# A change to a kernel

A Trainium2 kernel in raw Bass. Each change is traced through the code before it is run; then its result is given, and at the end why.

## The inputs

From the reference program:

~~~python
D_MODEL = 1024
BATCH = 1
SEQ = 256
DEPTH = 2
EPS = 1e-6
ROPE_THETA = 10000.0
D_FF = 2816
CONV_K = 4
BLOCK = 128
D_MIX = 2 * D_MODEL
SSD_WIDTH = D_MIX // 2
SSD_HEAD_DIM = 64
SSD_HEADS = SSD_WIDTH // SSD_HEAD_DIM
SSD_GROUPS = 2
SSD_STATE = 128
SSD_CONV_DIM = SSD_WIDTH + 2 * SSD_GROUPS * SSD_STATE
SSD_CHUNK = 128
ML_WIDTH = D_MIX - SSD_WIDTH
ML_HEADS = 4
ML_V_DIM = ML_WIDTH // ML_HEADS
ML_QK_DIM = ML_V_DIM // 2
ML_CHUNK = 128
HY_SPLITS = (SSD_WIDTH, SSD_CONV_DIM, SSD_HEADS, ML_HEADS * ML_QK_DIM, ML_HEADS * ML_QK_DIM,
             ML_WIDTH, ML_WIDTH, ML_HEADS, ML_HEADS)
HY_IN = sum(HY_SPLITS)
ATT_HEAD_DIM = 64
ATT_HEADS = D_MODEL // ATT_HEAD_DIM
IDX_HEADS = ATT_HEADS // 2
IDX_DIM = ATT_HEAD_DIM
TOPK_MAX = 256
SA_SPLITS = (ATT_HEADS * ATT_HEAD_DIM, ATT_HEAD_DIM, ATT_HEAD_DIM, IDX_HEADS * IDX_DIM, IDX_DIM, IDX_HEADS)
SA_IN = sum(SA_SPLITS)
N_EVEN = (DEPTH + 1) // 2
N_ODD = DEPTH // 2
GRID_W = 64
NA_HEADS = 8
NA_HEAD_DIM = 64
def setup_inputs(seed=0):
    out = dict(first_inputs(seed))
    for name, value in second_inputs(seed + 1).items():
        if name != "x":
            out[name + "_2"] = value
    return out
def setup_inputs(seed=0):
    import zlib
    import numpy as np
    out = dict(_drawn_inputs(seed))
    spreads = {}
    factors = {'hy_conv_b': 2.89,
     'hy_d_skip': 3.611,
     'hy_igate_bias': 64.0,
     'hy_mlstm_norm': 3.438,
     'sa_q_norm': 8.0,
     'sa_k_norm': 8.0,
     'na_q_norm_2': 8.0,
     'na_k_norm_2': 8.0,
     'na_rpb_2': 5.971,
     'gla_gf_up_2': 2.669,
     'gla_gf_bias_2': 22.546,
     'gla_gb_bias_2': 43.04,
     'gla_out_norm_2': 3.886,
     'mla_cq_norm_2': 8.0,
     'mla_ckv_norm_2': 8.0,
     'mla_q_norm_2': 8.0,
     'mla_k_norm_2': 8.0,
     'ffn2_norm_2': 2.696,
     'gla_gb_up_2': 8.0}
    for name, (base, spread) in spreads.items():
        noise = np.random.default_rng([zlib.crc32(name.encode()), seed]).standard_normal(out[name].shape)
        drawn = base * np.exp(spread * noise) if base else spread * noise
        out[name] = __import__('jax').numpy.asarray(drawn.astype(out[name].dtype))
    for name, factor in factors.items():
        out[name] = (out[name] * factor).astype(out[name].dtype)
    return out
~~~

## The kernel

This version passes the check below. Parts that the changes do not touch are left out, as marked.

~~~python
from contextlib import ExitStack
import concourse.bass as bass
import numpy as np
from concourse import mybir
F32 = mybir.dt.float32
F32R = mybir.dt.float32r
BF16 = mybir.dt.bfloat16
I32 = mybir.dt.int32
ALU = mybir.AluOpType
ACT = mybir.ActivationFunctionType
AX = mybir.AxisListType
P = 128
S = 256
TT = S // P
D = 1024
KD = D // P
FF = 2816
# ... lines 18 to 21 left out
SLOTS = 4
LEAD = 3
SLOT = 2048
COLS = 256
CHUNKS = FF // COLS
FF_K = FF // P
DOWN_KS = ((0, 8), (8, 16), (16, FF_K))
# ... lines 29 to 51 left out
SA_TILES = (4, 5, 6, 0, 1, 2, 3)
SA_W = [min(COLS, SA_IN - i * COLS) for i in SA_TILES]
# ... lines 54 to 77 left out
C_ID, C_CAUS_T, C_INV = 0, 128, 256
# ... lines 79 to 83 left out
FFN_PIECES = [SLOT] * FFN_UP + [COLS * (k1 - k0) for _ in range(4) for k0, k1 in DOWN_KS]
MIXER_PIECES = [[SLOT] * (6 + 4 + 12 + 8), [KD * w for w in SA_W] + [SLOT] * 4]
MIXER_PIECES += [[(k1 - k0) * 2 * Z_HALF for k0, k1 in Z_FIRST_KS] + [SLOT] * 2 + [2 * MLA_H * MLA_QK] + [SLOT] * 11
                 + [SLOT] * (3 * (4 + 2) + 4)] * 2
STAGES = 3 * len(MIXER_PIECES)
# ... lines 89 to 132 left out
        self.see, self.banks, self.piece = Tally(), Banks(), 0
# ... lines 134 to 139 left out
def two_blocks(nc, A, out):
    with ExitStack() as ctx:
# ... lines 142 to 145 left out
        xT = sb("xT", [P, KD, S])
        hT = sb("hT", [P, 2, KD, S], F32R)
        with ExitStack() as m:
            raw = sb("raw", [P, SLOTS, SLOT], where=m)
        part_lo = sb("part_lo", [P, SLOTS, SLOT], F32R)
        part_hi = sb("part_hi", [P, SLOTS, SLOT], F32R)
# ... lines 152 to 181 left out
        x_tok = squares[:, :].rearrange("p (a d) -> p a d", a=TT)
        gdec = sb("gdec", [P, 2, 2, 4])
        heads4 = sb("heads4", [ML_H, 1])
        acc = ctx.enter_context(nc.psum_tensor("acc", [P, 4, 512], F32))
        bank = ctx.enter_context(nc.psum_tensor("bank", [P, 4, 512], F32))
# ... lines 187 to 194 left out
        with ExitStack() as m:
            ff = sb("ff", [P, 2, FF_K, S], F32R, where=m)
# ... lines 197 to 288 left out
        raw_in = [sem(f"raw_in{i}") for i in range(SLOTS)]
# ... lines 290 to 293 left out
        piece_done = sem("piece_done")
# ... lines 295 to 318 left out
        out_done = sem("out_done")
# ... lines 320 to 322 left out
        down_low, down_added, first_full, first_ready = (
            sem("down_low_rows"), sem("down_added"), sem("last_pair_first_full"), sem("last_pair_first_ready"))
        out_full = sem("out_full")
        acc_full, acc_taken = sem("acc_full"), sem("acc_taken")
        x_ready, hT_hi, hT_ready = sem("x_ready"), sem("hT_hi"), sem("hT_ready")
# ... lines 328 to 339 left out
        x_token = sem("x_token")
# ... lines 341 to 346 left out
        steps = {n: sem(f"{n}_step") for n in ("pe", "act", "dve", "pool", "sp")}
        ident = const[:, C_ID:C_ID + P]
# ... lines 349 to 376 left out
        def load(t, src):
# ... lines 378 to 381 left out
            dst = raw[:, n % SLOTS, 0:k * src.shape[2]].rearrange("p (k c) -> p k c", k=k)
            t.e.dma_start(dst, src).then_inc(raw_in[n % SLOTS], 16)
# ... lines 384 to 391 left out
        def split_hi(t, n):
            if n < len(PIECES):
                size = PIECES[n]
                t.e.wait_ge(raw_in[n % SLOTS], 16 * (n // SLOTS + 1))
                t.e.activation(part_hi[:, n % SLOTS, 0:size], raw[:, n % SLOTS, 0:size], ACT.Copy).then_inc(hi_ready, 1)
        def split_lo(t, n):
            if n < len(PIECES):
                size = PIECES[n]
                t.e.wait_ge(hi_ready, n + 1)
                t.e.tensor_tensor(part_lo[:, n % SLOTS, 0:size], raw[:, n % SLOTS, 0:size],
                                  part_hi[:, n % SLOTS, 0:size].bitcast(F32), ALU.subtract).then_inc(lo_ready, 1)
# ... lines 403 to 408 left out
        def through(t):
            return SLOTS + t.piece
        def arrived(t):
# ... lines 412 to 414 left out
            return n % SLOTS
        def slot_cols(s, part, w=COLS):
            return parts[part][:, s, 0:KD * w].rearrange("p (k c) -> p k c", k=KD)
# ... lines 418 to 435 left out
        def ffn_sync(t, wg, wu, wd):
# ... lines 437 to 447 left out
            for b in range(4):
                for k0, k1 in DOWN_KS:
                    load(t, down[:, k0:k1, b * COLS:(b + 1) * COLS])
        def up_banks(c, which):
            return (acc if c % 2 else bank)[:, 2 * which:2 * which + 2, :]
        def high_of(banks):
            return banks[:, :, 0:S]
        def low_of(banks):
            return banks[:, :, S:2 * S]
        def down_banks(b):
# ... lines 458 to 473 stand in the diff
            def narrow(f, ks):
                for k in ks:
                    if f == 0:
                        hi_k(k)
                    pe.matmul(up_banks(0, 0)[:, f, 0:S], slot_cols(s, 1)[:, k, f * P:(f + 1) * P], hT[:, 0, k, :],
                              start=(k == 0), stop=False, skip_group_check=True)
            def both(f, ks):
                for k in ks:
                    if f == 0:
                        both_k(k)
                    mm = pe.matmul(up_banks(0, 0)[:, f, :].rearrange("p (h s) -> p h s", h=2),
                                   slot_cols(s, 0)[:, k, f * P:(f + 1) * P], hT[:, :, k, :], start=False,
                                   stop=(k == KD - 1), skip_group_check=True)
                return mm
            for f in range(2):
                narrow(f, range(0, KD - 2))
                both(f, range(0, KD - 2))
            for k in (KD - 2, KD - 1):
                for f in range(2):
                    narrow(f, (k,))
# ... lines 494 to 496 left out
        def ffn_up_opening(t, hi_k, both_k):
            pe = t.e
            for g in range(2):
                ks = range(g * KD // 2, (g + 1) * KD // 2)
# ... lines 501 to 504 left out
                for f in range(2):
                    for k in ks:
                        if f == 0:
                            hi_k(k)
                        pe.matmul(up_banks(0, 0)[:, f, 0:S], slot_cols(0, 1)[:, k, f * P:(f + 1) * P], hT[:, 0, k, :],
                                  start=(k == 0), stop=False, skip_group_check=True)
                for k in ks:
                    both_k(k)
                    for f in range(2):
                        mm = pe.matmul(up_banks(0, 0)[:, f, :].rearrange("p (h s) -> p h s", h=2),
                                       slot_cols(0, 0)[:, k, f * P:(f + 1) * P], hT[:, :, k, :], start=False,
                                       stop=(k == KD - 1), skip_group_check=True)
            mm.then_inc(piece_done, 1)
        def down_tile(pe, rows_hl, moving, d, first, last, passes=PASSES):
            for g, w in passes:
                mm = pe.matmul(acc[:, d // 2, (d % 2) * S:(d % 2 + 1) * S], rows_hl(w)[:, d * P:(d + 1) * P], moving(g),
# ... lines 521 to 538 stand in the diff
            all_taken(t)
            if k == 0:
                ffn_up_opening(t, *hT_waits(t))
            else:
                ffn_up_first(t, arrived(t), *hT_waits(t))
            ffn_up(t, 0, arrived(t), 1, between=lambda: root_col_tensor(t, acc[:, 3, :]))
            done = CHUNKS * k
            for c in range(1, CHUNKS):
                for which in range(2):
                    s = arrived(t)
                    if c == 1 and which == 0:
                        pe.wait_ge(acc_taken, 4 * t.acc_uses)
                    if c == 1 and which == 1:
# ... lines 552 to 555 left out
                    if c > 1:
                        pe.wait_ge(up_out if which else gate_out, done + c - 1)
                    if c == 2 and which == 1:
                        pe.wait_ge(root_row_ready, t.roots)
                    ffn_up(t, c, s, which)
            last_of_acc, last_of_bank = done + CHUNKS - 1, done + CHUNKS
            room = ((gate_out, last_of_acc), (gate_out, last_of_bank), (up_out, last_of_bank), (up_out, last_of_acc))
            for b in range(4):
                for j, (k0, k1) in enumerate(DOWN_KS):
                    s = arrived(t)
                    if j == 0:
                        pe.wait_ge(*room[b])
# ... lines 568 to 584 stand in the diff
            for c in range(CHUNKS):
                n = CHUNKS * k + c
                v = silu_gate[:, c % 2, :]
                act.wait_ge(piece_done, SLOTS + p + 2 * c + 1)
                if c:
                    act.wait_ge(gate_out, n)
                else:
                    act.wait_ge(sums_ready, 3 * (k // 2) + 2 * (k % 2) + 1)
                act.activation(low_rows[:, 0, :, :], low_of(up_banks(c, 0)), ACT.Copy).then_inc(gate_low, 1)
# ... lines 594 to 597 left out
                act.wait_ge(piece_done, SLOTS + p + 2 * c + 2)
                if c:
                    act.wait_ge(up_out, n)
                act.activation(low_rows[:, 1, :, :], low_of(up_banks(c, 1)), ACT.Copy).then_inc(up_low, 1)
# ... lines 602 to 612 left out
                act.activation(ff[:, 0, 2 * c:2 * c + 2, :], v.rearrange("p (f s) -> p f s", f=2), ACT.Copy)\
# ... lines 614 to 616 left out
        def ffn_down_scalar(t, at):
            act = t.e
            def high(k):
                act.activation(hT[:, 0, k, :], xT[:, k, :], ACT.Copy, scale=gain[:, at + k:at + k + 1]).then_inc(hT_hi, 1)
            def low_out(f0, f1):
                act.activation(down_rows[:, f0:f1, :], low_of(down_banks(b))[:, f0:f1, :], ACT.Copy).then_inc(down_low, 1)
            for b in range(4):
                next_hi(t)
                next_hi(t)
                if at is None and b:
                    x_out_scalar(t, b - 1)
                if b < 3:
                    act.wait_ge(piece_done, SLOTS + t.piece + 1)
                    low_out(0, 2)
                    next_hi(t)
                    act.wait_ge(x_ready, t.see(x_ready))
                    if at is not None:
# ... lines 634 to 646 stand in the diff
                if at is not None:
                    act.activation(square_rows[:, b, :, :], xT[:, 2 * b:2 * b + 2, :], ACT.Square).then_inc(x_squares, 1)
            next_hi(t)
# ... lines 650 to 658 stand in the diff
            for c in range(CHUNKS):
                n = CHUNKS * k + c
                v = silu_gate[:, c % 2, :].rearrange("p (f s) -> p f s", f=2)
                dve.wait_ge(piece_done, SLOTS + p + 2 * c + 1)
                dve.wait_ge(gate_low, n + 1)
                dve.tensor_tensor(v, high_of(up_banks(c, 0)), low_rows[:, 0, :, :], ALU.add).then_inc(gate_out, 1)
                if c == 0:
                    next_lo(t)
# ... lines 667 to 671 left out
                dve.wait_ge(piece_done, SLOTS + p + 2 * c + 2)
                dve.wait_ge(up_low, n + 1)
                dve.tensor_tensor(up_rows, high_of(up_banks(c, 1)), low_rows[:, 1, :, :], ALU.add).then_inc(up_out, 1)
# ... lines 675 to 687 left out
                dve.tensor_tensor(ff[:, 1, 2 * c:2 * c + 2, :], v, ff[:, 0, 2 * c:2 * c + 2, :].bitcast(F32), ALU.subtract)\
                    .then_inc(gated_ready, 1)
                if c == 1 and k == 0:
                    setup_vector(t)
        def ffn_down_vector(t, at):
            dve = t.e
            def added(k0, k1, sig):
                v, f0, f1 = xT[:, k0:k1, :], k0 % 2, k0 % 2 + k1 - k0
                dve.wait_ge(down_low, t.see(down_low))
                dve.scalar_tensor_tensor(v, high_of(down_banks(b))[:, f0:f1, :], 0.5, v, ALU.mult, ALU.add)\
                    .then_inc(down_added, 1)
# ... lines 699 to 704 stand in the diff
                                         hT[:, 0, k, :].bitcast(F32), ALU.mult, ALU.subtract).then_inc(hT_ready, 1)
            for b in range(4):
                next_lo(t)
                next_lo(t)
                if b < 3:
                    dve.wait_ge(piece_done, SLOTS + t.piece + 1)
                    added(2 * b, 2 * b + 2, x_ready)
                    next_lo(t)
                    if at is not None:
                        low(2 * b)
# ... lines 715 to 725 stand in the diff
                    dve.wait_ge(x_squares, t.see(x_squares))
                    if b:
                        t.link(dve.tensor_tensor(square_rows[:, 0, :, :], square_rows[:, 0, :, :], square_rows[:, b, :, :],
                                                 ALU.add))
            if at is not None:
                dve.tensor_tensor(sums[:, :], squares[:, 0:S], squares[:, S:2 * S], ALU.add).then_inc(sums_ready, 1)
            next_lo(t)
        def acc_is_free(t):
# ... lines 734 to 745 left out
        def root_row_tensor(t, out):
            pe = t.e
            pe.wait_ge(root_col_ready, t.see(root_col_ready))
            for a in range(TT):
                mm = pe.matmul(out[:, a * P:(a + 1) * P], root_col[:, a:a + 1].to_broadcast([P, P]), ident,
# ... lines 751 to 753 left out
        def pre_scalar(t, at):
            act = t.e
            for b in range(4):
                act.wait_ge(x_ready, t.see(x_ready))
                for k in (2 * b, 2 * b + 1):
                    act.activation(hT[:, 0, k, :], xT[:, k, :], ACT.Copy, scale=gain[:, at + k:at + k + 1])\
                        .then_inc(hT_hi, 1)
            act.activation(squares[:, :], xT[:, :, :].rearrange("p k s -> p (k s)"), ACT.Square).then_inc(x_squares, 1)
# ... lines 762 to 768 left out
        def acc_filled(t, b, all_told=False):
            if b < 3 or all_told:
                t.e.wait_ge(acc_full, t.see(acc_full))
            else:
                t.e.wait_ge(piece_done, SLOTS + t.piece + 2)
        def add_vector(t, b, scale):
            dve = t.e
            acc_filled(t, b, scale is None)
            v = xT[:, 2 * b:2 * b + 2, :]
# ... lines 778 to 781 left out
            ins.then_inc(x_ready, 1)
            dve.wait_ge(x_ready, t.see(x_ready))
            dve.sem_inc(acc_taken, 1)
            t.see(acc_taken)
        def pre_vector(t, at, scale):
# ... lines 787 to 789 left out
            def low(b):
                dve.wait_ge(hT_hi, t.see(hT_hi, 2))
                for k in (2 * b, 2 * b + 1):
                    dve.scalar_tensor_tensor(hT[:, 1, k, :], xT[:, k, :], gain[:, at + k:at + k + 1],
                                             hT[:, 0, k, :].bitcast(F32), ALU.mult, ALU.subtract).then_inc(hT_ready, 1)
# ... lines 795 to 868 left out
        def flip_tensor(t, src, n, rows_out=P, order=None):
            pe, out = t.e, []
            pe.wait_ge(flip_src, t.see(flip_src))
            for k0 in range(0, n, 2):
                b = claim(t)
                out.append((taken[b], t.banks.uses[b]))
                for k in range(k0, min(k0 + 2, n)):
                    for a in range(TT):
                        o = (k - k0) * S + a * P
                        mm = pe.transpose(bank[0:rows_out, b, o:o + P], src(k, a), ident if order is None else order)
                mm.then_inc(full[b], 1)
            return out
        def flip_out(t, dst, n, scale, rows_out, mine):
            for k0 in range(0, n, 2):
# ... lines 883 to 886 left out
                ks = range(k0, min(k0 + 2, n))
                if not callable(scale):
                    parts = [(dst[0:rows_out, k0:k0 + len(ks), :],
                              bank[0:rows_out, b, 0:len(ks) * S].rearrange("p (k s) -> p k s", s=S), scale)]
                else:
                    parts = [(dst[0:rows_out, k, :], bank[0:rows_out, b, (k - k0) * S:(k - k0 + 1) * S], scale(k))
                             for k in ks]
# ... lines 894 to 939 left out
        def project_tensor(t, widths, feature_major=False, h_waits=None, root=False):
            pe = t.e
            for i, w in enumerate(widths):
                s = arrived(t)
                b = claim(t, by_piece=True)
                def product(a, k, p, q, first, last, both=False):
                    if feature_major:
                        return pe.matmul(bank[:, b, a * S:(a + 1) * S], slot_cols(s, q)[:, k, a * P:(a + 1) * P],
                                         hT[:, p, k, :], start=first, stop=last)
                    return pe.matmul(bank[:, b, a * COLS:a * COLS + w], hT[:, p, k, a * P:(a + 1) * P],
                                     slot_cols(s, q, w)[:, k, :], start=first, stop=last, skip_group_check=both)
                if h_waits:
                    for ks in (range(KD - 1), range(KD - 1, KD)):
                        for a in range(2):
                            for k in ks:
# ... lines 955 to 958 left out
                            for k in ks:
# ... lines 960 to 982 left out
        def pair_tensor(t, pair, g, s=None, parts=range(TT)):
# ... lines 984 to 986 left out
            for a in parts:
                for k in range(4):
                    for p, q in PASSES:
                        mm = pe.matmul(bank_of(pair[a]), hT[:, p, 4 * g + k, a * P:(a + 1) * P],
# ... lines 991 to 996 left out
        def pair_scalar(t, pair, dst, done, func=ACT.Copy, scale=root_col):
            for a in range(TT):
                if a == 0:
                    t.e.wait_ge(full[pair[0]], t.banks.filled[pair[0]])
                else:
                    t.e.wait_ge(piece_done, SLOTS + done)
# ... lines 1003 to 1070 left out
        def out_piece(t, actT, k0, first=False, last=False):
            pe = t.e
            s = arrived(t)
            for d in range(KD):
                for k in (k0, k0 + 1):
                    mm = down_tile(pe, lambda w: slot_rows(s, w)[:, k - k0, :], lambda g: actT[:, g, k, :], d,
                                   first and k == k0, last and k != k0)
# ... lines 1078 to 1080 left out
        def hybrid_tensor(t):
# ... lines 1082 to 1087 left out
            def gates(ks, passes):
                for k in ks:
                    for p, q in passes:
                        (low_k if q else hi_k)(k)
                        mm = pe.matmul(bank[0:GATES, b, 0:S], w_gates_s[:, p, k, :], hT[:, q, k, :],
# ... lines 1093 to 1109 left out
            for h in range(2):
                pe.wait_ge(hy_xs, h + 1)
                for c in range(TT):
                    b = claim(t)
                    for k in range(4):
                        mm = pe.transpose(bank[:, b, k * P:(k + 1) * P], conv[:, 4 * h + k, c * P:(c + 1) * P], ident)
                    mm.then_inc(full[b], 1)
            b = claim(t)
            for g in range(SSD_G):
                mm = pe.transpose(bank[:, b, g * P:(g + 1) * P], conv[:, 8 + g, 0:P], ident)
# ... lines 1120 to 1131 left out
            def spread(n, h):
                b = claim(t)
                for j in range(2):
                    pe.matmul(bank[:, b, j * S:(j + 1) * S], picks[:, h + j:h + j + 1].to_broadcast([P, P]),
                              split_rows[:, n, :], start=(j == 0), stop=False, skip_group_check=True)
                pe.matmul(bank_of(b).rearrange("p (k n) -> p k n", k=4), hy_ident[:, :], masks, start=False, stop=True,
                          skip_group_check=True).then_inc(full[b], 1)
# ... lines 1139 to 1192 left out
            for h in range(ML_H):
                mm = pe.transpose(bank[:, b, h * P:(h + 1) * P], mk[:, h, 0:P], ident)
# ... lines 1195 to 1240 left out
            def flip(src, made, ks=range(0, 8, 2)):
                written = []
                for k0 in ks:
                    made(k0)
                    b = claim(t)
                    for k in (k0, k0 + 1):
                        for a in range(TT):
                            o = (k - k0) * S + a * P
                            mm = pe.transpose(bank[:, b, o:o + P], src(k, a), ident)
# ... lines 1250 to 1257 left out
            for k0 in range(0, 8, 2):
                pe.wait_ge(*y_made[k0 // 2])
                out_piece(t, yT, k0, first=(k0 == 0))
# ... lines 1261 to 1263 left out
            for k0 in range(0, 8, 2):
                pe.wait_ge(*h_made[k0 // 2])
                out_piece(t, hT, k0, last=(k0 == 6))
        def hybrid_scalar(t):
# ... lines 1268 to 1293 left out
            def v_out(dst):
                b = t.banks.take(by_piece=True)
                act.wait_ge(piece_done, SLOTS + t.piece + 1)
# ... lines 1297 to 1407 left out
        def hybrid_vector(t):
# ... lines 1409 to 1423 left out
            def xbc_out(i, b, piece):
                dve.wait_ge(piece_done, SLOTS + piece)
# ... lines 1426 to 1437 left out
            first = []
# ... lines 1439 to 1563 left out
            k1 = qk_bank()
# ... lines 1565 to 1831 left out
        def sparse_scalar(t):
            act = t.e
            tiles = [sa[:, :, i * COLS:i * COLS + w] for i, w in zip(SA_TILES, SA_W)]
# ... lines 1835 to 1837 left out
            def out_of(j, b=None):
# ... lines 1839 to 1841 left out
                act.wait_ge(piece_done, SLOTS + n0 + j + 1)
# ... lines 1843 to 1863 left out
            first = out_of(3)
# ... lines 1865 to 1867 left out
            act.wait_ge(*first)
# ... lines 1869 to 1877 left out
            squares_of(tiles[4], 4).then_inc(squares_ready, 1)
# ... lines 1879 to 1893 left out
            squares_of(tiles[5], 0).then_inc(sa_late_squares, 1)
# ... lines 1895 to 1914 left out
            for j in range(1, SA_H // 2 + 2):
# ... lines 1916 to 1919 left out
                if j == 1:
                    act.wait_ge(*last)
                    squares_of(tiles[6], 4).then_inc(sa_late_squares, 1)
# ... lines 1923 to 1925 left out
                if j > 1:
                    act.wait_ge(sa_value, j - 1)
                    act.activation(hT[:, 0, j - 2, :], bank[:, value_bank, 0:S], ACT.Copy).then_inc(sa_out_hi, 1)
# ... lines 1929 to 1942 left out
        def sparse_vector(t):
# ... lines 1944 to 1997 left out
            first = head_views(sa, 0, 8)
# ... lines 1999 to 2135 left out
        def branch_tensor(t, k0, second_half=None):
# ... lines 2137 to 2201 left out
        def na_tensor(t, l, pair):
# ... lines 2203 to 2234 left out
            for i in range(NA_H + 3):
# ... lines 2236 to 2246 left out
                if i >= 4 and i % 2 == 0:
# ... lines 2248 to 2251 left out
                    for st in range(TT):
                        for h in (h0, h0 + 1):
                            r = lo(h)
                            mm = pe.matmul(acc[r:r + 64, 3, 0:S], z[:, st, Z_NV + h * 64:Z_NV + (h + 1) * 64],
                                           soft_pT[:, h % 2, st * S:(st + 1) * S], start=(st == 0), stop=(st == TT - 1),
                                           skip_group_check=True)
# ... lines 2258 to 2385 left out
        def gla_tensor(t, l):
# ... lines 2387 to 2416 left out
            for parity in range(2):
                b = claim(t)
                r = 64 * parity
                for j in range(2):
                    h = 2 * j + parity
                    for a in range(TT):
                        o = (j * TT + a) * P
                        pe.matmul(bank[:, b, o:o + P], a_in[:, h, a, :], z[:, a, Z_GV + h * P:Z_GV + (h + 1) * P],
                                  start=True, stop=False, skip_group_check=True)
                        for d, c in (((0, 1), (1, 0), (1, 1)), ((0, 2), (0, 3), (1, 2)))[a]:
                            n = c - 1 if d == 0 else 2 - c
                            mm = pe.matmul(bank[64 * (c % 2):64 * (c % 2) + 64, b, o:o + P],
                                           ep[r:r + 64, d, j, c * 64:(c + 1) * 64], gst[r:r + 64, d, j, n, :],
                                           start=False, stop=False, skip_group_check=True)
# ... lines 2431 to 2462 left out
        def gla_vector(t, l):
# ... lines 2464 to 2466 left out
            for d in range(2):
# ... lines 2468 to 2470 left out
                for n in range(3):
                    c = n if d == 0 else 3 - n
                    for j in range(2):
                        o = (2 * j + n // 2) * P
                        added = bank[:, of_half[c % 2], o:o + P]
                        if n == 0:
                            ins = dve.tensor_copy(gst[:, d, j, 0, :], added)
                        else:
                            ins = dve.scalar_tensor_tensor(gst[:, d, j, n, :], gst[:, d, j, n - 1, :],
                                                           gdec[:, d, j, c:c + 1], added, ALU.mult, ALU.add)
# ... lines 2481 to 2515 left out
        def mla_tensor(t, l, go_made):
# ... lines 2517 to 2530 left out
            for i in range(MLA_H + 3):
                if i < MLA_H and i % 2 == 0:
                    pair = []
                    for h in (i, i + 1):
                        b = claim(t)
                        pair.append(b)
                        for a in range(TT):
                            pe.matmul(bank[:, b, a * S:(a + 1) * S], lqT[:, h, a * P:(a + 1) * P], lkT[:, h, :],
                                      start=(a == 0), stop=False, skip_group_check=True)
                    for a in range(TT):
                        for h, b in zip((i, i + 1), pair):
                            r = 64 * (h % 2)
                            mm = pe.matmul(bank[:, b, a * S:(a + 1) * S], lqrT[r:r + 64, h // 2, a * P:(a + 1) * P],
                                           lkrT[r:r + 64, h // 2, :], start=False, stop=True, skip_group_check=True)
# ... lines 2545 to 2548 left out
                if 0 <= h < MLA_H:
                    pe.wait_ge(mla_norm, MLA_H * l + h + 1)
                    b = claim(t)
                    for st in range(TT):
                        for a in range(TT):
                            o = st * S + a * P
                            mm = pe.transpose(bank[:, b, o:o + P], soft[:, h % 3, a, st * P:(st + 1) * P], ident)
# ... lines 2556 to 2570 left out
        def mla_scalar(t, l):
            act = t.e
            pair = None
            def fill(i):
# ... lines 2575 to 2579 left out
                elif i < 5:
# ... lines 2581 to 2654 left out
        def triple_tensor(t, l):
# ... lines 2656 to 2659 left out
            first = [claim(t, by_piece=(j == 3)) for j in range(4)]
            for n, (k0, k1) in enumerate(Z_FIRST_KS):
                s = arrived(t)
                for j, b in enumerate(first):
                    a, c = j // 2, j % 2 * Z_HALF
                    for k in range(k0, k1):
                        for p, q in PASSES:
                            if j == 0:
                                (low_k if p else hi_k)(k)
                            mm = pe.matmul(bank[:, b, 0:Z_HALF], hT[:, p, k, a * P:(a + 1) * P],
                                           slot_part(s, q, k1 - k0, 2 * Z_HALF)[:, k - k0, c:c + Z_HALF],
                                           start=(k == 0 and p + q == 0), stop=(k == KD - 1 and p == 1))
                    if k1 == KD and j < 3:
# ... lines 2673 to 2679 left out
            for b in first:
# ... lines 2681 to 2684 left out
            for d in range(2):
                for a in range(TT):
                    mm = pe.transpose(acc[0:16, 1, d * S + a * P:d * S + (a + 1) * P],
                                      z[:, a, Z_GL + 16 * d:Z_GL + 16 * d + 16], ident)
# ... lines 2689 to 2697 left out
            for i, n in enumerate((3, 4)):
# ... lines 2699 to 2736 left out
            def flip_mix(half):
                pe.wait_ge(mix_ready, t.see(mix_ready))
                for k0 in (4 * half, 4 * half + 2):
                    b = claim(t)
                    for k in (k0, k0 + 1):
                        for a in range(TT):
                            mm = pe.transpose(bank[:, b, (k - k0) * S + a * P:(k - k0) * S + (a + 1) * P],
                                              mix[:, a, k * P:(k + 1) * P], ident)
                    mm.then_inc(full[b], 1)
                    banks.append(evicted(t, b))
            def out_tile(s, d, k, passes=PASSES):
                return down_tile(pe, lambda w: slot_rows(s, w)[:, k % 2, :], lambda g: hT[:, g, k, :], d, k == 0,
# ... lines 2749 to 2778 left out
        def triple_scalar(t, l):
            act = t.e
            first = [t.banks.take(by_piece=(j == 3)) for j in range(4)]
# ... lines 2782 to 2784 left out
            for j, b in enumerate(first):
# ... lines 2786 to 2788 left out
                else:
                    act.wait_ge(piece_done, SLOTS + t.piece + 1)
                act.activation(z[:, a, o:o + Z_HALF], bank[:, b, 0:Z_HALF], ACT.Copy, scale=root_col[:, a:a + 1])\
                    .then_inc(taken[b], 1)
            for b in first:
# ... lines 2794 to 2812 left out
            for i, n in enumerate((3, 4)):
# ... lines 2814 to 2873 left out
            for k0 in range(0, KD, 2):
# ... lines 2875 to 2877 left out
                act.activation(hT[:, 0, k0:k0 + 2, :], halves(b), ACT.Copy, scale=0.5).then_inc(mix_hi, 1)
# ... lines 2879 to 2882 left out
        def triple_vector(t, l):
# ... lines 2884 to 2908 left out
            for at, table in zip((R_MQ, R_MK), tables):
                lo, hi = (rows[:, at + P + n:at + P + n + 32].unsqueeze(1).to_broadcast([P, TT, 32]) for n in (0, 32))
                for n, (c, g) in enumerate(((cos, lo), (sin, hi), (sin, lo), (cos, hi))):
# ... lines 2912 to 2936 left out
            def turn(lo, hi, table, out_lo, out_hi, tmp):
                for n, v in enumerate((lo, hi, lo, hi)):
# ... lines 2939 to 2989 left out
            for k0 in range(0, KD, 2):
# ... lines 2991 to 2995 left out
                dve.scalar_tensor_tensor(hT[:, 1, k0:k0 + 2, :], halves(b), 0.5, hT[:, 0, k0:k0 + 2, :].bitcast(F32),
# ... lines 2997 to 3019 left out
        def setup_vector(t):
# ... lines 3021 to 3024 left out
            dve.tensor_copy(hy_ident[:, :], ident)
# ... lines 3026 to 3045 left out
        block = ctx.enter_context(nc.Block())
        @block.sync
        def _(sp):
            t = Thread(sp, steps["sp"])
            for half in range(2):
                c = slice(half * 512, (half + 1) * 512)
                sp.dma_start(x_tok[:, :, c], A["x"][0].rearrange("(a p) d -> p a d", p=P)[:, :, c]).then_inc(x_in[half], 16)
            for n in range(4):
# ... lines 3054 to 3064 stand in the diff
            smalls.append((dst, src))
        at = 0
        for name in ("ffn_norm", "mix_norm", "ffn1_norm_2", "mix_norm_2", "ffn2_norm_2"):
            v = A[name].rearrange("l i (k p) -> (l i k) p", p=P) if len(A[name].shape) == 3 else \
                A[name].rearrange("l (k p) -> (l k) p", p=P)
            small(gain_rows[at:at + v.shape[0], 0, :], v)
            at += v.shape[0]
        at = 0
# ... lines 3073 to 3101 left out
        def _(act):
            t = Thread(act, steps["act"])
            act.dma_start(ident, A["constants"][:, 0:P]).then_inc(ident_in, 16)
# ... lines 3105 to 3108 left out
            for b in range(4):
                act.wait_ge(x_ready, t.see(x_ready))
                for k in (2 * b, 2 * b + 1):
                    act.activation(hT[:, 0, k, :], xT[:, k, :], ACT.Copy, scale=gain[:, k:k + 1]).then_inc(hT_hi, 1)
# ... lines 3113 to 3115 left out
            act.activation(squares[:, :], xT[:, :, :].rearrange("p k s -> p (k s)"), ACT.Square).then_inc(x_squares, 1)
# ... lines 3117 to 3125 left out
        def _(pool):
# ... lines 3127 to 3134 left out
            pool.wait_ge(piece_done, SLOTS + len(FFN_PIECES) + len(MIXER_PIECES[0]) - 7)
# ... lines 3136 to 3138 left out
            def layer_rows(l):
                for d, v in enumerate((A["gla_gf_bias_2"], A["gla_gb_bias_2"])):
# ... lines 3141 to 3143 left out
                for d, v in enumerate((A["gla_gf_up_2"], A["gla_gb_up_2"])):
# ... lines 3145 to 3147 left out
            def pieces_through(n):
                return SLOTS + sum(len(FFN_PIECES) + len(m) for m in MIXER_PIECES[:n + 1]) + n * len(FFN_PIECES)
# ... lines 3150 to 3186 left out
        def _(dve):
# ... lines 3188 to 3199 left out
            def low_part(k):
                if k % 2 == 0:
                    dve.wait_ge(hT_hi, t.see(hT_hi, 2))
                dve.scalar_tensor_tensor(hT[:, 1, k, :], xT[:, k, :], gain[:, k:k + 1], hT[:, 0, k, :].bitcast(F32),
# ... lines 3204 to 3229 left out
        def _(pe):
            t = Thread(pe, steps["pe"])
            t.acc_uses = t.roots = 0
            pe.sem_inc(piece_done, SLOTS)
            pe.wait_ge(setup_v, 1)
            pe.wait_ge(ident_in, 16)
            for c in range(4):
# ... lines 3237 to 3243 left out
                for k in (2 * c, 2 * c + 1):
                    for a in range(TT):
                        mm = pe.transpose(acc[:, c, (k % 2) * S + a * P:(k % 2) * S + (a + 1) * P],
                                          x_tok[:, a, k * P:(k + 1) * P], ident)
# ... lines 3248 to 3276 left out
~~~

## The check

Each version is built for the chip and then run in the instruction-level simulator with its race detector on. The run must end, and the outputs must be finite and agree with the reference within bounds. A version can fail by a data race, a semaphore race, a deadlock, NaN or inf, wrong values, a read of memory that it has not written, or a refusal by the build. The simulator fills memory that was never written with NaN and refuses most reads of bytes that still belong to an earlier tile.

## Change 1, to the kernel above

~~~diff
--- before.py
+++ after.py
@@ -458,16 +458,29 @@
             return (acc, bank, bank, acc)[b][:, (0, 0, 2, 2)[b]:(2, 2, 4, 4)[b], :]
         def ffn_up(t, c, s, which, between=None):
             pe = t.e
-            for f in range(2):
-                b = up_banks(c, which)[:, f, :]
-                for k in range(KD):
-                    pe.matmul(b.rearrange("p (h s) -> p h s", h=2), slot_cols(s, 0)[:, k, f * P:(f + 1) * P],
-                              hT[:, :, k, :], start=(k == 0), stop=False, skip_group_check=True)
-                for k in range(KD):
-                    mm = pe.matmul(b[:, 0:S], slot_cols(s, 1)[:, k, f * P:(f + 1) * P], hT[:, 0, k, :],
-                                   start=False, stop=(k == KD - 1), skip_group_check=True)
-                if between and f == 0:
+            tiles = up_banks(c, which)
+            narrow_first = which == 0
+            def wide(first):
+                for f in range(2):
+                    for k in range(KD):
+                        mm = pe.matmul(tiles[:, f, :].rearrange("p (h s) -> p h s", h=2),
+                                       slot_cols(s, 0)[:, k, f * P:(f + 1) * P], hT[:, :, k, :], start=(first and k == 0),
+                                       stop=(not first and k == KD - 1), skip_group_check=True)
+                return mm
+            def narrow(first):
+                for f in range(2):
+                    for k in range(KD):
+                        mm = pe.matmul(tiles[:, f, 0:S], slot_cols(s, 1)[:, k, f * P:(f + 1) * P], hT[:, 0, k, :],
+                                       start=(first and k == 0), stop=(not first and k == KD - 1), skip_group_check=True)
+                return mm
+            if narrow_first:
+                narrow(True)
+                mm = wide(False)
+            else:
+                wide(True)
+                if between:
                     between()
+                mm = narrow(False)
             mm.then_inc(piece_done, 1)
         def ffn_up_first(t, s, hi_k, both_k):
             pe = t.e
@@ -521,18 +534,36 @@
                                start=(first and d % 2 == 0 and g + w == 0), stop=(last and g == 1),
                                skip_group_check=True)
             return mm
-        def ffn_down(t, k, b, s, ks, on_first=None):
+        def ffn_down(t, b, s, k0, k1, split_end):
             pe = t.e
-            for f in range(2):
-                out = down_banks(b)[:, f, :]
-                for i in ks:
-                    pe.matmul(out.rearrange("p (h s) -> p h s", h=2), slot_cols(s, 0)[:, i - ks.start, f * P:(f + 1) * P],
-                              ff[:, :, i, :], start=(i == 0), stop=False, skip_group_check=True)
-                for i in ks:
-                    mm = pe.matmul(out[:, 0:S], slot_cols(s, 1)[:, i - ks.start, f * P:(f + 1) * P], ff[:, 0, i, :],
-                                   start=False, stop=(i == FF_K - 1), skip_group_check=True)
-                if on_first and f == 0:
-                    on_first(mm)
+            tiles = down_banks(b)
+            narrow_first = (3 * b + k0 // 8) % 2 == 0
+            def wide(f, first):
+                for k in range(k0, k1):
+                    mm = pe.matmul(tiles[:, f, :].rearrange("p (h s) -> p h s", h=2),
+                                   slot_cols(s, 0)[:, k - k0, f * P:(f + 1) * P], ff[:, :, k, :], start=(first and k == 0),
+                                   stop=(not first and k == FF_K - 1), skip_group_check=True)
+                return mm
+            def narrow(f, first):
+                for k in range(k0, k1):
+                    mm = pe.matmul(tiles[:, f, 0:S], slot_cols(s, 1)[:, k - k0, f * P:(f + 1) * P], ff[:, 0, k, :],
+                                   start=(first and k == 0), stop=(not first and k == FF_K - 1), skip_group_check=True)
+                return mm
+            if split_end:
+                wide(0, True)
+                narrow(0, False).then_inc(first_full, 1)
+                wide(1, True)
+                mm = narrow(1, False)
+            elif narrow_first:
+                narrow(0, True)
+                narrow(1, True)
+                wide(0, False)
+                mm = wide(1, False)
+            else:
+                wide(0, True)
+                wide(1, True)
+                narrow(0, False)
+                mm = narrow(1, False)
             mm.then_inc(piece_done, 1)
         def ffn_tensor(t, k):
             pe = t.e
@@ -568,17 +599,21 @@
                     if b == 0:
                         pe.wait_ge(gated_ready, done + (k1 + 1) // 2)
                     split_end = b == 3 and j == len(DOWN_KS) - 1
-                    ffn_down(t, k, b, s, range(k0, k1), (lambda mm: mm.then_inc(first_full, 1)) if split_end else None)
+                    ffn_down(t, b, s, k0, k1, split_end)
                     if k == 7 and b and j == 0:
                         out_flip_tensor(t, b - 1)
         def out_flip_tensor(t, b):
             pe = t.e
-            pe.wait_ge(x_ready, 4 * STAGES + b + 1)
-            for a in range(TT):
-                for k in range(2):
-                    mm = pe.transpose(down_banks(b)[:, 0, a * S + k * P:a * S + (k + 1) * P],
-                                      xT[:, 2 * b + k, a * P:(a + 1) * P], ident)
-            mm.then_inc(out_full, 1)
+            for k in range(2):
+                if b == 3 and k == 0:
+                    pe.wait_ge(first_ready, 8)
+                else:
+                    pe.wait_ge(x_ready, 4 * STAGES + b + 1)
+                for a in range(TT):
+                    o = a * P if b == 3 else a * S + k * P
+                    mm = pe.transpose(down_banks(b)[:, k if b == 3 else 0, o:o + P], xT[:, 2 * b + k, a * P:(a + 1) * P], ident)
+                if b == 3 or k:
+                    mm.then_inc(out_full, 1)
         def ffn_scalar(t, k):
             act = t.e
             p = t.piece
@@ -634,13 +669,9 @@
                         high(2 * b)
                         high(2 * b + 1)
                 else:
-                    act.wait_ge(first_full, t.see(first_full))
-                    low_out(0, 1)
+                    act.wait_ge(first_ready, t.see(first_ready))
                     if at is not None:
-                        act.wait_ge(first_ready, t.see(first_ready))
                         high(2 * b)
-                    act.wait_ge(piece_done, SLOTS + t.piece + 1)
-                    low_out(1, 2)
                     act.wait_ge(x_ready, t.see(x_ready))
                     if at is not None:
                         high(2 * b + 1)
@@ -650,9 +681,11 @@
             if at is None:
                 x_out_scalar(t, 3)
         def x_out_scalar(t, b):
-            t.e.wait_ge(out_full, b + 1)
-            t.e.activation(x_tok[:, :, b * S:(b + 1) * S], down_banks(b)[:, 0, :].rearrange("p (a c) -> p a c", a=TT),
-                           ACT.Copy).then_inc(x_token, 1)
+            for n, w in ((0, P), (1, P)) if b == 3 else ((0, S),):
+                c = b * S + n * P
+                t.e.wait_ge(out_full, b + 1 + n)
+                t.e.activation(x_tok[:, :, c:c + w], down_banks(b)[:, n, 0:TT * w].rearrange("p (a c) -> p a c", a=TT),
+                               ACT.Copy).then_inc(x_token, 1)
         def ffn_vector(t, k):
             dve = t.e
             p = t.piece
@@ -699,6 +732,12 @@
                 dve.wait_ge(down_added, t.see(down_added))
                 dve.scalar_tensor_tensor(v, down_rows[:, f0:f1, :], 0.5, v, ALU.mult, ALU.add).then_inc(sig, 1)
                 dve.wait_ge(sig, t.see(sig))
+            def both_added(f, sig):
+                v = xT[:, 2 * b + f, :]
+                dve.scalar_tensor_tensor(v, low_of(down_banks(b))[:, f, :], 0.5, v, ALU.mult, ALU.add).then_inc(down_added, 1)
+                dve.wait_ge(down_added, t.see(down_added))
+                dve.scalar_tensor_tensor(v, high_of(down_banks(b))[:, f, :], 0.5, v, ALU.mult, ALU.add).then_inc(sig, 1)
+                dve.wait_ge(sig, t.see(sig))
             def low(k):
                 dve.wait_ge(hT_hi, t.see(hT_hi))
                 dve.scalar_tensor_tensor(hT[:, 1, k, :], xT[:, k, :], gain[:, at + k:at + k + 1],
@@ -715,11 +754,11 @@
                         low(2 * b + 1)
                 else:
                     dve.wait_ge(first_full, t.see(first_full))
-                    added(2 * b, 2 * b + 1, first_ready)
+                    both_added(0, first_ready)
                     if at is not None:
                         low(2 * b)
                     dve.wait_ge(piece_done, SLOTS + t.piece + 1)
-                    added(2 * b + 1, 2 * b + 2, x_ready)
+                    both_added(1, x_ready)
                     if at is not None:
                         low(2 * b + 1)
                 if at is not None:
@@ -3054,11 +3093,11 @@
                 ffn_sync(t, *FFNS[2 * n][:3])
                 MIXERS[n][1](t, *MIXERS[n][5])
                 ffn_sync(t, *FFNS[2 * n + 1][:3])
-            for b in range(4):
-                sp.wait_ge(x_token, b + 1)
-                sp.dma_start(out[0].rearrange("(a p) d -> p a d", p=P)[:, :, b * S:(b + 1) * S],
-                             x_tok[:, :, b * S:(b + 1) * S]).then_inc(out_done, 16)
-            sp.wait_ge(out_done, 64)
+            for n, (c, w) in enumerate(((0, S), (S, S), (2 * S, S), (3 * S, P), (3 * S + P, P))):
+                sp.wait_ge(x_token, n + 1)
+                sp.dma_start(out[0].rearrange("(a p) d -> p a d", p=P)[:, :, c:c + w],
+                             x_tok[:, :, c:c + w]).then_inc(out_done, 16)
+            sp.wait_ge(out_done, 80)
         SA_LATER, LAYER_LATER = 3, 6
         smalls = []
         def small(dst, src):
~~~

### Trace

1. Hunks in order.
 - `ffn_up`: matmul order per piece; `which == 0` runs the narrow pass first, otherwise the wide pass first. Banks `up_banks(c, which)`; `between()` moves; `piece_done` stays on the last matmul.
 - `ffn_down`: new signature, alternating order, a `split_end` branch that increments `first_full`. Banks `down_banks(b)`.
 - `ffn_tensor` and `out_flip_tensor`: new call; the b = 3 flip is split into two banks with two `out_full` increments, its first half gated by `first_ready`.
 - `ffn_down_scalar`: for b = 3 both `low_out` calls and their waits go, and the `first_ready` wait becomes unconditional.
 - `x_out_scalar`: two copies for b = 3, two `x_token` increments.
 - `ffn_down_vector`'s helpers: new `both_added`, reading PSUM directly, used twice for b = 3.
 - Sync: five output DMAs, `out_done` 80.

2. `ffn_up`, which = 0, c = 2. `up_banks(2, 0)` is `bank[:, 0:2, :]`, and each f owns one 2 KiB bank. `narrow(True)` on f = 0 starts at k = 0 over columns 0:256, then f = 1 does the same in its own bank. `wide(False)` then writes 512 columns with start False. Do columns 256:512 add onto stale data? The Trainium skill's PSUM page says a starting matmul clears the written-bits of the whole bank in the quadrants it writes, 128 partitions here. The first wide matmul (k = 0) therefore overwrites 256:512 and adds on 0:256; k = 1..7 add everywhere. The f = 1 start touches another bank, so it clears nothing of f = 0. Stop falls on k = 7 of the wide pass. Sums are complete.

3. `ffn_up`, which = 1. `wide(True)` starts each bank at k = 0 over all 512 columns; `narrow(False)` adds on 0:256. Does `between` lose its place? The one printed user passes it with which = 1, where the call stands. It writes `acc[:, 3, :]`, while chunk 0 uses `bank[:, 2:4, :]`; the open groups are in other banks. It still precedes this piece's `piece_done`, as before. Its internals are left out, but its position relative to semaphores on this queue is the same: after `arrived`, before `piece_done`.

4. Are low weights present when narrow goes first? `arrived(t)` is left out in part. The old `ffn_up` had no wait between its wide matmuls and the narrow ones reading `slot_cols(s, 1)`, so `arrived` was the only guard for both parts on that queue; no wait is skipped by reordering. Moving operands `hT[:, 0]` are a subset of what wide reads.

5. `ffn_down`, by (b, k0). `narrow_first` takes (3b + k0//8): b = 0 gives 0, 1, 2, so narrow, wide, narrow; b = 1 gives 3, 4, 5, so wide, narrow, wide; b = 3 gives 9, 10, 11. Start needs `first and k == 0`: at (0, 0) the narrow pass starts; at (1, 0) the wide pass does. For k0 = 8 or 16 no start occurs, so earlier sums survive. At (0, 0) the wide pass later overwrites the cleared upper half, as in step 2. Stop: the second pass at k = 21, only in the pieces ending at 22. Weight index `k - k0` runs to at most 7, within the slot. `gated_ready` is waited before the call, and covers `ff` high and low for wide and narrow alike.

6. `split_end`, b = 3, k0 = 16. Wide then narrow on f = 0, then `first_full`; then f = 1 and `piece_done`. Is `acc` bank 2 final at `first_full`? The TensorE page says matmuls complete in program order, and every later one writes `acc` bank 3. It is final.

7. `both_added(0, first_ready)`. `dve.wait_ge(first_full, t.see(first_full))` precedes it. The first instruction reads `low_of(down_banks(3))[:, 0, :]`, shape [128, 256], with `v = xT[:, 6, :]`: one PSUM input and one SBUF input, which the PSUM page allows. It increments `down_added`, the engine waits, the second adds the high half and raises `first_ready`. The read of `v` after write is fenced. VectorE reads bank 2 while TensorE writes bank 3: no collision. `both_added(1, x_ready)` follows the `piece_done` wait and reads bank 3 when PE has finished it. The value is x + 0.5·low + 0.5·high, as before apart from rounding order.

8. Do counts still agree? `down_low`: three `low_out` increments per FFN and three `added` calls, each with one `see`. `down_added`: three plus two per FFN, every one seen by VectorE. `first_full`: one increment, seen once by VectorE. `first_ready`: one per FFN, seen by VectorE and now by ScalarE in every FFN, including the last, giving 8. All balance.

9. What did the removed ScalarE waits order? ScalarE's `piece_done` wait in b = 3 protected `low_out(1, 2)`, now gone. The following `high(2 * b + 1)` still waits on `x_ready`, which VectorE raises after its own `piece_done` wait. `high(2 * b)` waits on `first_ready`. Then VectorE's `low(2 * b)` waits on `hT_hi`, so there is no cycle: `first_ready`, high(6), low(6), `x_ready`, high(7), low(7).

10. VectorE no longer waits on `down_low` before writing `xT` rows 6 and 7. Might ScalarE still read them? Earlier ScalarE reads (high, Square) lie in the preceding stage and feed `x_squares`, which the printed FFN tail waits on; this stage's three `down_low` waits also come later than those reads on ScalarE's FIFO. The suspicion closes.

11. Can PE reuse `acc` banks 2 and 3 too early now that VectorE reads the low halves? The printed next acc write in an FFN is the root tensor, whose waits are left out. Both banks' last readers end before `x_ready` and low(7), a point that previously also closed the high reads; ScalarE's former reads ended no later. The set of later signals covering the banks does not weaken.

12. Output flip. `STAGES` is 3 · 4 = 12, and x_ready before the last FFN is 4 + 44 = 48. For b = 0..2 both k trips wait 49 + b, then `out_full` rises once at k = 1: 1, 2, 3. For b = 3, k = 0 waits `first_ready` 8, reached in the eighth FFN, then writes `acc` bank 2 columns 0:256 from `xT[:, 6]`. VectorE has finished both reads of bank 2 and the write of row 6; it may be reading bank 3. `out_full` 4. k = 1 waits 52 and writes bank 3 from row 7; VectorE is done there. `out_full` 5. The b = 3 call itself is in a left-out line; its signature is unchanged.

13. `x_out_scalar(t, 3)`: n = 0 waits 4, reads bank 2 [0:256] as [128, 2, 128], where `o = a * P` matches, into columns 768:896; n = 1 waits 5, bank 3, 896:1024. ScalarE on bank 2 beside PE on bank 3 is bank-disjoint. For b < 3, `0:512` with c = 256 matches `a * S + k * P`. Deadlock? ScalarE reaches this after `x_ready`; PE needs only VectorE. None.

14. `x_token` reaches 5; the sync loop waits 1..5 for ranges 0, 256, 512, 768, 896 with widths 256, 256, 256, 128, 128, covering 1024 columns once. Five DMAs times 16 give 80, a total that only full completion meets. The sources stay unwritten afterwards.

15. Weighing: no fault found. The riskiest new access is the flip into `acc` bank 2 while VectorE still works on bank 3; `pe.wait_ge(first_ready, 8)` closes it, with the separate bank `k if b == 3 else 0`. The remaining doubt is in left-out waits. Forecast: the version should pass.

Verdict before the run: it passes the check (chance of passing: 92 in 100).

### Result

The version passed the check. It also gave the right result on a Trainium2 chip.

## Why change 1 passed

A near version failed with a data race:

~~~text
PsumBankConflict: PSUM bank conflict (core 0): Activation READ(acc) and the earlier PE WRITE(acc) both use PSUM bank 2, partitions 0-31, and nothing orders them: the earlier instruction is PE instruction #13590 and engine Activation is only synchronized with PE instructions through #13588.
Prior Instruction I-23443 :  PE Matmult out=[dt.float32@acc_set+1408:[[2048, 128], [1, 128]]] in=[dt.float32@const_set:[[288, 128], [1, 128]], dt.float32@xT_set+1920:[[2048, 128], [1, 128]]] start_tensor_calc=True stop_tensor_calc=True is_transpose=True tile_size=(128, 128) tile_position=(0, 0)  update:S[out_full]++1
[cut]
~~~

From that version to this one:

~~~diff
--- before.py
+++ after.py
@@ -611,6 +611,6 @@
                     pe.wait_ge(x_ready, 4 * STAGES + b + 1)
                 for a in range(TT):
-                    mm = pe.transpose(down_banks(b)[:, 0, a * S + k * P:a * S + (k + 1) * P],
-                                      xT[:, 2 * b + k, a * P:(a + 1) * P], ident)
+                    o = a * P if b == 3 else a * S + k * P
+                    mm = pe.transpose(down_banks(b)[:, k if b == 3 else 0, o:o + P], xT[:, 2 * b + k, a * P:(a + 1) * P], ident)
                 if b == 3 or k:
                     mm.then_inc(out_full, 1)
@@ -682,8 +682,9 @@
                 x_out_scalar(t, 3)
         def x_out_scalar(t, b):
-            tiles = down_banks(b)[:, 0, :].rearrange("p (a c) -> p a c", a=TT)
-            for c, w in ((0, P), (P, P)) if b == 3 else ((0, S),):
-                t.e.wait_ge(out_full, b + 1 + c // P)
-                t.e.activation(x_tok[:, :, b * S + c:b * S + c + w], tiles[:, :, c:c + w], ACT.Copy).then_inc(x_token, 1)
+            for n, w in ((0, P), (1, P)) if b == 3 else ((0, S),):
+                c = b * S + n * P
+                t.e.wait_ge(out_full, b + 1 + n)
+                t.e.activation(x_tok[:, :, c:c + w], down_banks(b)[:, n, 0:TT * w].rearrange("p (a c) -> p a c", a=TT),
+                               ACT.Copy).then_inc(x_token, 1)
         def ffn_vector(t, k):
             dve = t.e
~~~

The tightest place is the last output flip. For b = 3, `x_out_scalar` starts copying after `out_full` 4, while TensorE may still be transposing row 7.

In the passing version, `down_banks(b)[:, k if b == 3 else 0, o:o + P]` puts row 6 in acc bank 2 and row 7 in acc bank 3. ScalarE reads `down_banks(b)[:, n, 0:TT * w]` only after `out_full, b + 1 + n`, so each bank has its own signal.

The near version wrote both rows to index 0, which is bank 2. The message names a write at acc_set+1408 = 2·512 + 384, which is bank 2, column 384: k = 1, a = 1. Its source xT_set+1920 = 7·256 + 128 is row 7, second token half. PE #13590 is that write. ScalarE was ordered only through #13588, which fits the k = 0 signal (likely), so its read after `out_full` 4 was unordered with the write.

The columns are disjoint, but the rule goes by bank and quadrant. The message reports it that way, and the Trainium skill's PSUM page says TensorE writes and ScalarE reads collide even at disjoint columns. The near version on a chip: not run.

The trace in hindsight. The forecast was right. Step 13 decided it: "ScalarE on bank 2 beside PE on bank 3 is bank-disjoint" is exactly what the near version lacked. Step 15 ranked the VectorE pairing as riskiest, yet cited the same separate-bank index. 

Recounts agree: `first_ready` 8, `x_ready` 49 to 52, `out_full` 5, `x_token` 5, `out_done` 80.

Steps 3, 4 and 11 rested partly on left-out lines: the body behind `between`, `arrived`, and the waits before acc is reused. The simulator pass settles those doubts for the checker, and the chip run gave the right result.

To carry over. When a PSUM evacuation is split so that the reader starts on a partial signal, check that the writes still to come fall in another bank or quadrant; disjoint columns of one bank are not enough.
